# A change to a kernel

A Trainium2 kernel in Tile. Each change is traced through the code before it is run; then its result is given, and at the end why.

## The inputs

From the reference program:

~~~python
D_MODEL = 1024
BATCH = 1
SEQ = 512
DEPTH = 2
HEAD_DIM = 64
ROT_DIM = HEAD_DIM // 4
ROPE_THETA = 500000.0
NORM_EPS = 1e-6
D_FF = 2816
MOBA_HEADS = 8
MOBA_BLOCK = 256
MOBA_TOPK = 3
MOBA_Q_CHUNK = 64
MOBA_WIDTH = MOBA_HEADS * HEAD_DIM
GMLP_GROUPS = 8
GMLP_GROUP_DIM = 64
GMLP_CHUNK = 128
GMLP_WIDTH = GMLP_GROUPS * GMLP_GROUP_DIM
EVEN_IN = 3 * MOBA_WIDTH + 2 * GMLP_WIDTH
EVEN_OUT = MOBA_WIDTH + GMLP_WIDTH
DIFF_HEADS = 8
DIFF_QK_DIM = HEAD_DIM
DIFF_V_DIM = 2 * HEAD_DIM
DIFF_QK_WIDTH = DIFF_HEADS * 2 * DIFF_QK_DIM
DIFF_WIDTH = DIFF_HEADS * DIFF_V_DIM
ODD_IN = 2 * DIFF_QK_WIDTH + DIFF_WIDTH
DIFF_Q_BLOCK = 128
N_EVEN = (DEPTH + 1) // 2
N_ODD = DEPTH // 2
kernel_name = 'hybrid_moba_gmlp_diffattn_macaron'
_gather_blocks = jax.vmap(jax.vmap(lambda tab, idx: tab[idx]))
_drawn_inputs = setup_inputs
def setup_inputs(seed: int = 0) -> dict:
    key = jax.random.key(seed)
    ks = iter(jax.random.split(key, 32))
    nrm = lambda shape, scale: jax.random.normal(next(ks), shape, jnp.float32) * scale
    gain = lambda shape: 1.0 + nrm(shape, 0.02)
    return {
        'x': nrm((BATCH, SEQ, D_MODEL), 1.0),
        'ffn_pre_norm': gain((DEPTH, D_MODEL)),
        'ffn_pre_w_gate': nrm((DEPTH, D_MODEL, D_FF), D_MODEL ** -0.5),
        'ffn_pre_w_up': nrm((DEPTH, D_MODEL, D_FF), D_MODEL ** -0.5),
        'ffn_pre_w_down': nrm((DEPTH, D_FF, D_MODEL), D_FF ** -0.5),
        'mix_norm': gain((DEPTH, D_MODEL)),
        'ffn_post_norm': gain((DEPTH, D_MODEL)),
        'ffn_post_w_gate': nrm((DEPTH, D_MODEL, D_FF), D_MODEL ** -0.5),
        'ffn_post_w_up': nrm((DEPTH, D_MODEL, D_FF), D_MODEL ** -0.5),
        'ffn_post_w_down': nrm((DEPTH, D_FF, D_MODEL), D_FF ** -0.5),
        'even_w_in': nrm((N_EVEN, D_MODEL, EVEN_IN), D_MODEL ** -0.5),
        'even_w_out': nrm((N_EVEN, EVEN_OUT, D_MODEL), EVEN_OUT ** -0.5),
        'gmlp_ln_g': gain((N_EVEN, GMLP_GROUPS, GMLP_GROUP_DIM)),
        'gmlp_ln_b': nrm((N_EVEN, GMLP_GROUPS, GMLP_GROUP_DIM), 0.02),
        'gmlp_w_s': nrm((N_EVEN, GMLP_GROUPS, GMLP_CHUNK, GMLP_CHUNK), GMLP_CHUNK ** -0.5),
        'gmlp_b_s': 1.0 + nrm((N_EVEN, GMLP_GROUPS, GMLP_CHUNK), 0.02),
        'odd_w_in': nrm((N_ODD, D_MODEL, ODD_IN), D_MODEL ** -0.5),
        'odd_w_out': nrm((N_ODD, DIFF_WIDTH, D_MODEL), DIFF_WIDTH ** -0.5),
        'diff_lambda_q1': nrm((N_ODD, DIFF_QK_DIM), 0.1),
        'diff_lambda_k1': nrm((N_ODD, DIFF_QK_DIM), 0.1),
        'diff_lambda_q2': nrm((N_ODD, DIFF_QK_DIM), 0.1),
        'diff_lambda_k2': nrm((N_ODD, DIFF_QK_DIM), 0.1),
        'diff_subln_g': gain((N_ODD, DIFF_V_DIM)),
        'final_norm': gain((D_MODEL,)),
    }
def setup_inputs(seed=0):
    import zlib
    import numpy as np
    out = dict(_drawn_inputs(seed))
    spreads = {}
    factors = {'ffn_pre_norm': 4.38,
     'mix_norm': 2.799,
     'ffn_post_norm': 5.684,
     'gmlp_ln_g': 21.991,
     'gmlp_ln_b': 22.312,
     'gmlp_b_s': 6.495,
     'diff_lambda_q2': 2.931,
     'diff_subln_g': 56.296,
     'final_norm': 8.488}
    for name, (base, spread) in spreads.items():
        noise = np.random.default_rng([zlib.crc32(name.encode()), seed]).standard_normal(out[name].shape)
        drawn = base * np.exp(spread * noise) if base else spread * noise
        out[name] = __import__('jax').numpy.asarray(drawn.astype(out[name].dtype))
    for name, factor in factors.items():
        out[name] = (out[name] * factor).astype(out[name].dtype)
    return out
~~~

## The kernel

This version passes the check below.

~~~python
import math
from contextlib import ExitStack
import numpy as np
import concourse.bass as bass
import concourse.tile as tile
from concourse import mybir
from concourse.masks import make_identity
from concourse._compat import with_exitstack
F32 = mybir.dt.float32
F32R = mybir.dt.float32r
I32 = mybir.dt.int32
AF = mybir.ActivationFunctionType
OP = mybir.AluOpType
AX = mybir.AxisListType
P = 128
T = 512
D = 1024
KT = D // P
TT = T // P
FF = 2816
NF = FF // P
HF = NF // 2
EPS = 1e-6
BIG = 3.0e38
LAMBDA_INIT = 0.8 - 0.6 * math.exp(-0.3 * 1)
@with_exitstack
def trunk_kernel(ctx: ExitStack, tc: tile.TileContext, a, out):
    nc = tc.nc
    const = ctx.enter_context(tc.tile_pool(name="const", bufs=1))
    act = ctx.enter_context(tc.tile_pool(name="act", bufs=1))
    wp = ctx.enter_context(tc.tile_pool(name="wp", bufs=3))
    sm = ctx.enter_context(tc.tile_pool(name="sm", bufs=2))
    ps = ctx.enter_context(tc.tile_pool(name="ps", bufs=8, space=bass.MemoryType.PSUM))
    def bank(name):
        return ps.tile([P, 512], F32, name=name, tag="bank")
    BUFS = {"h": 23, "qk": 12, "tmp": 6, "row": 4}
    def t2k(tag, name, dt=F32):
        return act.tile([P, T], dt, name=name, tag=tag, bufs=BUFS[tag])
    def tmp(name, dt=F32):
        return t2k("tmp", name, dt)
    RAW, SPLIT, AHEAD = 3, 3, 2
    class Stream:
        def __init__(self):
            self.slots, self.chunks, self.pend = [], [], {}
            self.loaded, self.halves, self.cur = [], [], 0
        def add(self, srcs, fn):
            first = len(self.chunks)
            self.chunks += srcs
            self.slots.append((first, len(self.chunks), fn))
        def later(self, n, fn):
            self.pend.setdefault(self.cur + n, []).append(fn)
        def load_to(self, n):
            while len(self.loaded) < min(n, len(self.halves) + RAW, len(self.chunks)):
                src = self.chunks[len(self.loaded)]
                raw = wp.tile([P, src.shape[1]], F32, name="w_raw", tag="raw", bufs=RAW)
                nc.scalar.dma_start(raw, src)
                self.loaded.append(raw)
        def split_to(self, n):
            while len(self.halves) < min(n, len(self.chunks)):
                self.load_to(len(self.halves) + 1)
                raw = self.loaded[len(self.halves)]
                hi = wp.tile(raw.shape, F32R, name="w_hi", tag="whi", bufs=SPLIT)
                lo = wp.tile(raw.shape, F32R, name="w_lo", tag="wlo", bufs=SPLIT)
                nc.scalar.activation(hi, raw, AF.Copy)
                nc.vector.tensor_sub(lo, raw, hi.bitcast(F32))
                self.halves.append((hi, lo))
        def run(self):
            for i, (first, end, fn) in enumerate(self.slots):
                self.split_to(end)
                self.load_to(end + AHEAD)
                if i + 1 < len(self.slots):
                    self.split_to(self.slots[i + 1][1])
                self.step()
                fn(*self.halves[first:end])
            self.drain()
        def step(self):
            self.cur += 1
            for aux in self.pend.pop(self.cur, ()):
                aux()
        def drain(self):
            while self.pend:
                self.step()
    st = Stream()
    def mm3(o, sh, sl, mh, ml, first, last):
        nc.tensor.matmul(o, sh, mh, start=first, stop=False)
        nc.tensor.matmul(o, sh, ml, start=False, stop=False)
        nc.tensor.matmul(o, sl, mh, start=False, stop=last)
    x = [act.tile([P, T], F32, name=f"x{k}", tag=f"x{k}") for k in range(KT)]
    gains = const.tile([P, 7, KT], F32, name="gains")
    nc.scalar.dma_start(gains, a["gains"])
    ident = const.tile([P, P], F32, name="ident")
    make_identity(nc, ident)
    ones1 = const.tile([P, 1], F32, name="ones1")
    nc.vector.memset(ones1, 1.0)
    def rsqrt(dst, src, scale, n):
        v = sm.tile([P, n], F32, name="rs_v")
        nc.vector.tensor_scalar(v, src, scale, EPS, op0=OP.mult, op1=OP.add)
        h = sm.tile([P, n], I32, name="rs_h")
        nc.vector.tensor_scalar(h, v.bitcast(I32), 1, None, op0=OP.arith_shift_right)
        y = sm.tile([P, n], I32, name="rs_y")
        nc.vector.tensor_scalar(y, h, -1.0, float(0x5F3759DF), op0=OP.mult, op1=OP.add)
        y = y.bitcast(F32)
        for it in range(3):
            t = sm.tile([P, n], F32, name="rs_t")
            nc.vector.scalar_tensor_tensor(t, y, -0.5, y, op0=OP.mult, op1=OP.mult)
            nc.vector.tensor_mul(t, t, v)
            z = dst if it == 2 else sm.tile([P, n], F32, name="rs_z")
            nc.vector.scalar_tensor_tensor(z, t, 1.5, y, op0=OP.add, op1=OP.mult)
            y = z
    class Norm:
        def __init__(self, idx):
            self.idx = idx
            self.hi, self.lo = {}, {}
            self.acc = None
        def gain(self, k):
            return gains[:, self.idx, k:k + 1]
        def split(self, k):
            g = self.gain(k)
            hi = act.tile([P, T], F32R, name=f"xh{k}", tag=f"xh{k}")
            lo = act.tile([P, T], F32R, name=f"xl{k}", tag=f"xl{k}")
            nc.scalar.activation(hi, x[k], AF.Copy, scale=g)
            nc.vector.scalar_tensor_tensor(lo, x[k], g, hi.bitcast(F32), op0=OP.mult, op1=OP.subtract)
            self.hi[k], self.lo[k] = hi, lo
        def square(self, k, by_act=False):
            if k == KT - 1:
                self.sq = t2k("row", "sq")
                nc.scalar.activation(self.sq, x[k], AF.Square)
                return
            new = self.acc is None
            if new:
                self.acc = t2k("row", "acc")
            sq = self.acc if new else tmp("sq")
            if by_act:
                nc.scalar.activation(sq, x[k], AF.Square)
            else:
                nc.gpsimd.tensor_mul(sq, x[k], x[k])
            if not new:
                nc.gpsimd.tensor_add(self.acc, self.acc, sq)
        def feed(self, k):
            self.split(k)
            self.square(k)
        def sums(self):
            pc = bank("pc")
            for t in range(TT):
                s = slice(t * P, (t + 1) * P)
                nc.tensor.matmul(pc[:, t:t + 1], self.acc[:, s], ones1, start=True, stop=False)
                nc.tensor.matmul(pc[:, t:t + 1], self.sq[:, s], ones1, start=False, stop=True)
            self.col = sm.tile([P, TT], F32, name="rcol", bufs=2)
            rsqrt(self.col, pc[:, :TT], 1.0 / D, TT)
        def spread(self, keep_psum=False):
            self.row = bcast_row(self.col, "R", keep_psum)
        def finish_soon(self):
            st.later(1, self.sums)
            st.later(2, self.spread)
    def bcast_row(col, name, keep_psum=False):
        pr = bank("pr")
        for t in range(TT):
            nc.tensor.transpose(pr[:, t * P:(t + 1) * P], col[:, t:t + 1].to_broadcast([P, P]), ident)
        if keep_psum:
            return pr
        row = t2k("row", name)
        nc.scalar.activation(row, pr, AF.Copy)
        return row
    def split(src, name, tag):
        hi, lo = t2k(tag, name + "h", F32R), t2k(tag, name + "l", F32R)
        nc.scalar.activation(hi, src, AF.Copy)
        nc.vector.tensor_sub(lo, src, hi.bitcast(F32))
        return hi, lo
    def project(b, w, norm, ks=range(KT)):
        for k in ks:
            s = slice(k * P, (k + 1) * P)
            mm3(b, w[0][:, s], w[1][:, s], norm.hi[k], norm.lo[k], k == 0, k == KT - 1)
    def ffn(which, norm, feed):
        gu, wd = a[f"gu{which}"], a[f"wd{which}"]
        H = {}
        def product(f, pg, pu):
            g = tmp("g")
            nc.vector.tensor_mul(g, pg, norm.row)
            nc.scalar.activation(g, g, AF.Silu)
            u = tmp("u")
            nc.vector.tensor_mul(u, pu, norm.row)
            nc.vector.tensor_mul(u, u, g)
            H[f] = split(u, "h", "h")
        def first(wg, wu):
            norm.finish_soon()
            pg, pu = bank("pg"), bank("pu")
            for ks in (range(KT - 1), range(KT - 1, KT)):
                for b, w in ((pg, wg), (pu, wu)):
                    project(b, w, norm, ks)
            st.later(2, lambda: product(0, pg, pu))
        banks = {}
        def gate(f):
            def fn(w):
                banks[f] = bank("pg")
                project(banks[f], w, norm)
            return fn
        def up(f):
            def fn(w):
                b = bank("pu")
                project(b, w, norm)
                product(f, banks[f], b)
            return fn
        def down(half, d, f0, f1):
            def fn(w):
                if f0 == 0:
                    banks["y"] = bank("py")
                py = banks["y"]
                for f in range(f0, f1):
                    s = slice((f - f0) * P, (f - f0 + 1) * P)
                    h = H[half * HF + f]
                    mm3(py, w[0][:, s], w[1][:, s], h[0], h[1], f == 0, f == HF - 1)
                if f1 == HF:
                    nc.vector.scalar_tensor_tensor(x[d], py, 0.5, x[d], op0=OP.mult, op1=OP.add)
                    if half == 1:
                        feed(d)
            return fn
        for half in range(2):
            for f in range(half * HF, (half + 1) * HF):
                if f == 0:
                    st.add([gu[f, 0], gu[f, 1]], first)
                else:
                    st.add([gu[f, 0]], gate(f))
                    st.add([gu[f, 1]], up(f))
            for d in range(KT):
                for f0, f1 in ((0, 6), (6, HF)):
                    st.add([wd[half, d][:, f0 * P:f1 * P]], down(half, d, f0, f1))
    def out_proj(w, halves, hi, lo, feed):
        py = {}
        def mul(d, ws, ks):
            for k in ks:
                s = slice(((d % 2) * 4 + k % 4) * P, ((d % 2) * 4 + k % 4 + 1) * P)
                mm3(py[d], ws[0][:, s], ws[1][:, s], hi[k], lo[k],
                    k == halves[0][0], k == halves[1][-1])
        def done(d):
            nc.vector.tensor_add(x[d], py[d], x[d])
            feed(d)
        def begin(p):
            def fn(ws):
                for d in (2 * p, 2 * p + 1):
                    py[d] = bank("py")
                    mul(d, ws, halves[0])
            return fn
        def end(p):
            def fn(ws):
                for d in (2 * p, 2 * p + 1):
                    mul(d, ws, halves[1])
                    done(d)
            return fn
        def end_early(wa, wb):
            done_ks = {d: [] for d in range(4)}
            for k in halves[1]:
                for d in range(4):
                    if k in hi:
                        mul(d, (wa, wb)[d // 2], [k])
                        done_ks[d].append(k)
                st.step()
            st.drain()
            for d in range(4):
                mul(d, (wa, wb)[d // 2], [k for k in halves[1] if k not in done_ks[d]])
                done(d)
        st.add([w[0, 0]], begin(0))
        st.add([w[1, 0]], begin(1))
        st.add([w[0, 1], w[1, 1]], end_early)
        for p in (2, 3):
            st.add([w[p, 0]], begin(p))
            st.add([w[p, 1]], end(p))
    mask = const.tile([P, 512], F32, name="mask")
    nc.gpsimd.memset(mask, 0.0)
    nc.gpsimd.affine_select(mask[:, 384:], mask[:, 384:], pattern=[[-1, P]], compare_op=OP.is_ge,
                            fill=-BIG, base=0, channel_multiplier=1)
    NSW = 2
    swaps = []
    for i in range(NSW):
        t = const.tile([P, T], F32, name=f"swap{i}")
        nc.gpsimd.memset(t, 0.0)
        swaps.append(t)
    n_swap = [0]
    def rope_tables(norm):
        both = []
        for n in range(2):
            t = t2k("row", "rope")
            nc.scalar.dma_start(t, a["rope"][:, n])
            nc.gpsimd.tensor_mul(t, t, norm.row)
            both.append(t)
        return both
    def rotated(pq, tables):
        cr, sr = tables
        raw = tmp("raw")
        nc.scalar.activation(raw, pq, AF.Copy)
        sw = swaps[n_swap[0] % NSW]
        n_swap[0] += 1
        for h in (0, 64):
            nc.sync.dma_start(sw[h:h + 8], raw[h + 8:h + 16])
            nc.sync.dma_start(sw[h + 8:h + 16], raw[h:h + 8])
        q = tmp("q")
        nc.vector.tensor_mul(q, pq, cr)
        nc.gpsimd.tensor_mul(sw, sw, sr)
        nc.gpsimd.tensor_add(q, q, sw)
        hi, lo = tmp("qh", F32R), tmp("ql", F32R)
        nc.scalar.activation(hi, q, AF.Copy)
        nc.vector.tensor_sub(lo, q, hi.bitcast(F32))
        return hi, lo
    class Pair:
        def __init__(self):
            self.QS, self.KH, self.KL = [], [], []
        def q(self, b, tables):
            hi, lo = rotated(b, tables)
            for h in range(2):
                r = slice(h * 64, h * 64 + 64)
                t = t2k("qk", "qs", F32R)
                nc.sync.dma_start(t[0:64].bitcast(F32), hi[r].bitcast(F32))
                nc.sync.dma_start(t[64:128].bitcast(F32), lo[r].bitcast(F32))
                self.QS.append(t)
        def k(self, b, tables):
            hi, lo = rotated(b, tables)
            for h in range(2):
                r = slice(h * 64, h * 64 + 64)
                for src, lst in ((hi, self.KH), (lo, self.KL)):
                    t = t2k("qk", "ks", F32R)
                    nc.sync.dma_start(t[0:64].bitcast(F32), src[r].bitcast(F32))
                    nc.sync.dma_start(t[64:128].bitcast(F32), src[r].bitcast(F32))
                    lst.append(t)
        def scores(self, c, su, o, ebufs):
            nm = sm.tile([P, TT], F32, name="nm")
            es, ss = [], []
            for i in range(TT):
                n = P * (i + 1)
                nn = max(n, 256)
                if i < 2:
                    if i == 0:
                        b = bank("s")
                    s = b[:, i * 256:(i + 1) * 256]
                else:
                    s = bank("s")
                q = self.QS[c][:, i * P:(i + 1) * P]
                nc.tensor.matmul(s[:, :nn], q, self.KH[c][:, :nn], start=True, stop=False)
                nc.tensor.matmul(s[:, :nn], q, self.KL[c][:, :nn], start=False, stop=True)
                ss.append(s)
            for i in range(TT):
                n = P * (i + 1)
                e = act.tile([P, n], F32, name=f"e{i}", tag=f"e{i}", bufs=ebufs)
                nc.vector.tensor_tensor_reduce(e, ss[i][:, :n], mask[:, 512 - n:], -0.125, BIG,
                                               op0=OP.add, op1=OP.min, accum_out=nm[:, i:i + 1])
                nc.scalar.activation(e, e, AF.Exp, bias=nm[:, i:i + 1], scale=-1.0,
                                     accum_out=su[:, o + i:o + i + 1])
                es.append(e)
            return es
    def transposed(probs):
        out_, pts = [], []
        for j in range(TT):
            n = (TT - j) * P
            pt = pts[2][:, 256:] if j == 3 else bank("pt")
            for i in range(j, TT):
                nc.tensor.transpose(pt[:, (i - j) * P:(i - j + 1) * P], probs[i][:, j * P:(j + 1) * P], ident)
            pts.append(pt)
        for j in range(TT):
            n = (TT - j) * P
            pt = pts[j]
            hi = act.tile([P, n], F32 if j == TT - 1 else F32R, name=f"ph{j}", tag=f"ph{j}")
            nc.scalar.activation(hi, pt[:, :n], AF.Copy)
            lo = None
            if j < TT - 1:
                lo = act.tile([P, n], F32R, name=f"pl{j}", tag=f"pl{j}")
                nc.vector.tensor_sub(lo, pt[:, :n], hi.bitcast(F32))
            out_.append((hi, lo))
        return out_
    def attend(v, cols, pt):
        vh, vl, vw = v
        o = bank("o")
        for j in range(TT):
            hi, lo = pt[j]
            oo = o[:, j * P:]
            if j == TT - 1:
                nc.tensor.matmul(oo, vw[:, cols], hi, start=False, stop=True)
            else:
                mm3(oo, vh[j][:, cols], vl[j][:, cols], hi, lo, j == 0, False)
        return o
    def evac_value(t, b, c, vh, vl, vw):
        if t == TT - 1:
            nc.scalar.activation(vw, b, AF.Copy, scale=c)
        else:
            nc.scalar.activation(vh[t], b, AF.Copy, scale=c)
            nc.vector.scalar_tensor_tensor(vl[t], b, c, vh[t].bitcast(F32), op0=OP.mult, op1=OP.subtract)
    def project_tokens(w, norm, begin, evac):
        b = []
        def part(c):
            def fn(ws):
                if c == 0:
                    begin()
                    b.extend(bank("pv") for _ in range(TT))
                for e in range(2):
                    k = 2 * c + e
                    s = slice(e * 512, e * 512 + 512)
                    for t in range(TT):
                        r = slice(t * P, (t + 1) * P)
                        mm3(b[t], norm.hi[k][:, r], norm.lo[k][:, r], ws[0][:, s], ws[1][:, s],
                            k == 0, k == KT - 1)
                if c == 3:
                    evac(b)
            return fn
        for c in range(4):
            st.add([w[c]], part(c))
    def qk_slots(w, norm, tables, pair, hold, after):
        def fn(o):
            def go(ws):
                b = bank("pq")
                project(b, ws, norm)
                def evac():
                    (pair.q if o == 0 else pair.k)(b, tables())
                    if o == 1:
                        after()
                if hold:
                    st.later(hold - o, evac)
                else:
                    evac()
            return go
        st.add([w[0]], fn(0))
        st.add([w[1]], fn(1))
    def even_mixer(norm, feed):
        mh, ml = {}, {}
        box = {}
        wsh, wsl = [], []
        gh, gl, cen, u = {}, {}, {}, {}
        s2 = sm.tile([P, TT, 8], F32, name="ln_s2", bufs=1)
        rs = sm.tile([P, TT, 8], F32, name="ln_rs", bufs=1)
        def begin():
            norm.finish_soon()
            st.later(3, lambda: box.update(rope=rope_tables(norm)))
            for c in range(2):
                ws = tmp("ws")
                nc.scalar.dma_start(ws, a["ws"][:, c * T:(c + 1) * T])
                v = ws.rearrange("p (g t) -> p g t", t=P)
                nc.gpsimd.affine_select(v, v, pattern=[[0, 4], [1, P]], compare_op=OP.is_ge, fill=0.0,
                                        base=0, channel_multiplier=-1)
                hi, lo = split(ws, "ws", "qk")
                wsh.append(hi)
                wsl.append(lo)
            for n, src in (("lng", a["ln"][0]), ("lnb", a["ln"][1])):
                box[n] = act.tile([P, T], F32, name=n, tag="e3", bufs=EB)
                nc.scalar.dma_start(box[n], src)
            bs = act.tile([P, T], F32, name="bs", tag="e3", bufs=EB)
            nc.scalar.dma_start(bs, a["bs"])
            box["bs"] = bs.rearrange("p (m t) -> p m t", t=P)
        def by_group(g):
            return g.rearrange("p (g d) -> p g d", d=64)
        def evac_gate(b):
            for t in range(TT):
                g = t2k("qk", "gv")
                nc.scalar.activation(g, b[t], AF.Gelu_apprx_tanh, scale=norm.col[:, t:t + 1])
                cen[t] = g
            for t in range(TT):
                st.later(1 + t // 2, lambda t=t: center(t))
            st.later(3, finish_gate)
        def center(t):
            g = cen[t]
            mean = sm.tile([P, 8], F32, name="ln_m")
            nc.vector.tensor_reduce(mean, by_group(g), axis=AX.X, op=OP.add)
            nc.vector.tensor_scalar(mean, mean, 1.0 / 64, None, op0=OP.mult)
            nc.vector.tensor_tensor(by_group(g), by_group(g), mean[:, :, None].to_broadcast([P, 8, 64]),
                                    op=OP.subtract)
            sq = tmp("sq")
            nc.gpsimd.tensor_mul(sq, g, g)
            nc.vector.tensor_reduce(s2[:, t], by_group(sq), axis=AX.X, op=OP.add)
        def finish_gate():
            rsqrt(rs.rearrange("p t g -> p (t g)"), s2.rearrange("p t g -> p (t g)"), 1.0 / 64, TT * 8)
            for t in range(TT):
                g = cen[t]
                nc.vector.tensor_tensor(by_group(g), by_group(g),
                                        rs[:, t, :, None].to_broadcast([P, 8, 64]), op=OP.mult)
                nc.gpsimd.tensor_mul(g, g, box["lng"])
                nc.gpsimd.tensor_add(g, g, box["lnb"])
            st.later(1, lambda: [split_gate(t) for t in range(TT)])
        def split_gate(t):
            gh[t], gl[t] = split(cen[t], "g", "h")
        project_tokens(a["eg"], norm, begin, evac_gate)
        def unit(c):
            def fn(ws):
                b = bank("pu")
                project(b, ws, norm)
                w = t2k("qk", "u")
                nc.vector.tensor_mul(w, b, norm.row)
                nc.scalar.activation(w, w, AF.Gelu_apprx_tanh)
                u[c] = w
            return fn
        for c in range(4):
            st.add([a["eu"][c]], unit(c))
        def mix_group(m):
            s = slice(m * P, (m + 1) * P)
            mix = tmp("mix")
            mixv = mix.rearrange("p (n t) -> p n t", t=P)
            for nn in range(2):
                b = bank("mixp")
                for e in range(2):
                    n = 2 * nn + e
                    w = slice((m % 2) * 256, (m % 2 + 1) * 256)
                    mm3(b[:, e * 256:(e + 1) * 256], gh[n][:, s], gl[n][:, s],
                        wsh[m // 2][:, w], wsl[m // 2][:, w], True, True)
                bv = b.rearrange("p (n g t) -> p n g t", n=2, g=2)
                for h in range(2):
                    r = slice(h * 64, h * 64 + 64)
                    nc.vector.tensor_tensor(mixv[r, 2 * nn:2 * nn + 2], bv[r, :, h],
                                            box["bs"][r, m:m + 1, :].to_broadcast([64, 2, P]), op=OP.add)
            nc.vector.tensor_mul(mix, mix, u[m])
            mh[4 + m], ml[4 + m] = split(mix, "m", "h")
        def begin_values():
            for m in range(4):
                st.later(1 + m, lambda m=m: mix_group(m))
        def evac_values(b):
            vh = [t2k("h", "vh", F32R) for _ in range(TT - 1)]
            vl = [t2k("h", "vl", F32R) for _ in range(TT - 1)]
            vw = t2k("h", "vw")
            for t in range(TT):
                evac_value(t, b[t], norm.col[:, t:t + 1], vh, vl, vw)
            box["v"] = (vh, vl, vw)
        project_tokens(a["ev"], norm, begin_values, evac_values)
        def head(p, pair, h):
            keep = {}
            def s():
                keep["su"] = sm.tile([P, TT], F32, name="su")
                keep["e"] = pair.scores(h, keep["su"], 0, EB)
                su = keep["su"]
                nc.vector.reciprocal(su, su)
                for i, e in enumerate(keep["e"]):
                    nc.gpsimd.tensor_scalar(e, e, su[:, i:i + 1], 0.0, op0=OP.mult, op1=OP.add)
            def t():
                keep["pt"] = transposed(keep["e"])
            def o():
                o_ = attend(box["v"], slice(p * P, (p + 1) * P), keep["pt"])
                if h == 0:
                    mh[p], ml[p] = t2k("h", "mh", F32R), t2k("h", "ml", F32R)
                r = slice(h * 64, h * 64 + 64)
                nc.scalar.activation(mh[p][r], o_[r], AF.Copy)
                nc.vector.tensor_sub(ml[p][r], o_[r], mh[p][r].bitcast(F32))
            st.later(EV[0] + h, s)
            st.later(EV[1] + h, t)
            st.later(EV[2] + h, o)
        for p in range(4):
            pair = Pair()
            qk_slots(a["eqk"][p], norm, lambda: box["rope"], pair, 0,
                     lambda p=p, pair=pair: [head(p, pair, h) for h in range(2)])
        out_proj(a["eo"], ([4, 5, 6, 7], [0, 1, 2, 3]), mh, ml, feed)
    def odd_mixer(norm, feed):
        mh, ml = {}, {}
        box = {}
        def begin():
            norm.finish_soon()
            st.later(2, lambda: box.update(rope=rope_tables(norm)))
            lv = tmp("lv")[:, :256].rearrange("p (n d) -> p n d", d=64)
            nc.scalar.dma_start(lv, a["lam"])
            lp = tmp("lp")[:, :128].rearrange("p (n d) -> p n d", d=64)
            nc.vector.tensor_mul(lp, lv[:, 0:2], lv[:, 2:4])
            ld = sm.tile([P, 2], F32, name="ld", bufs=1)
            nc.vector.tensor_reduce(ld, lp, axis=AX.X, op=OP.add)
            nc.scalar.activation(ld, ld, AF.Exp)
            neg_lam = sm.tile([P, 1], F32, name="neg_lam", bufs=1)
            nc.vector.tensor_sub(neg_lam, ld[:, 1:2], ld[:, 0:1])
            nc.vector.tensor_scalar(neg_lam, neg_lam, -LAMBDA_INIT, None, op0=OP.add)
            sg = sm.tile([P, 1], F32, name="sg", bufs=1)
            nc.scalar.dma_start(sg, a["subg"])
            nc.vector.tensor_scalar(sg, sg, 1.0 - LAMBDA_INIT, None, op0=OP.mult)
            box["neg_lam"], box["sg"] = neg_lam, sg
        def head(h, pair):
            keep = {}
            def s0():
                keep["su"] = sm.tile([P, 2 * TT], F32, name="su2")
                keep["e0"] = pair.scores(0, keep["su"], 0, EB)
            def s1():
                su = keep["su"]
                e0, e1 = keep["e0"], pair.scores(1, su, TT, EB)
                nc.vector.reciprocal(su, su)
                nc.vector.tensor_scalar(su[:, TT:], su[:, TT:], box["neg_lam"], None, op0=OP.mult)
                for i in range(TT):
                    nc.gpsimd.tensor_scalar(e1[i], e1[i], su[:, TT + i:TT + i + 1], 0.0,
                                            op0=OP.mult, op1=OP.add)
                    nc.vector.scalar_tensor_tensor(e0[i], e0[i], su[:, i:i + 1], e1[i],
                                                   op0=OP.mult, op1=OP.add)
            def t():
                keep["pt"] = transposed(keep["e0"])
            def o():
                o_ = attend(box["v", h // 2], slice((h % 2) * P, (h % 2 + 1) * P), keep["pt"])
                keep["o"] = t2k("qk", "o")
                nc.scalar.activation(keep["o"], o_, AF.Copy)
                sq = tmp("sq")
                nc.gpsimd.tensor_mul(sq, keep["o"], keep["o"])
                keep["sq"] = sq
            def c():
                pc = bank("pc")
                for t in range(TT):
                    nc.tensor.matmul(pc[:, t:t + 1], keep["sq"][:, t * P:(t + 1) * P], ones1,
                                     start=True, stop=True)
                keep["col"] = sm.tile([P, TT], F32, name="ocol")
                rsqrt(keep["col"], pc[:, :TT], 1.0 / P, TT)
            def r():
                row = bcast_row(keep["col"], "orow", True)
                on = keep["o"]
                nc.vector.scalar_tensor_tensor(on, on, box["sg"], row, op0=OP.mult, op1=OP.mult)
                mh[h], ml[h] = split(on, "m", "h")
            for n, fn in zip(OD, (s0, s1, t, o, c, r)):
                st.later(n, fn)
        def values(p):
            def fn(wa, wb):
                b = [bank("pv"), bank("pv")]
                for t in range(TT):
                    r = slice(t * P, (t + 1) * P)
                    for k in range(KT):
                        w = (wa, wb)[k // 4]
                        s = slice((k % 4) * 256, (k % 4 + 1) * 256)
                        mm3(b[t // 2][:, (t % 2) * 256:(t % 2 + 1) * 256], norm.hi[k][:, r], norm.lo[k][:, r],
                            w[0][:, s], w[1][:, s], k == 0, k == KT - 1)
                halves = [t2k("h", "v", F32R).rearrange("p (n c) -> p n c", n=2) for _ in range(3)]
                vh = [halves[t][:, 0] for t in range(TT - 1)]
                vl = [halves[t][:, 1] for t in range(TT - 1)]
                vw = t2k("h", "vw")[:, :256]
                for t in range(TT):
                    evac_value(t, b[t // 2][:, (t % 2) * 256:(t % 2 + 1) * 256], norm.col[:, t:t + 1], vh, vl, vw)
                box["v", p] = (vh, vl, vw)
            st.add([a["ov"][p, 0], a["ov"][p, 1]], fn)
        for h in range(8):
            pair = Pair()
            if h == 0:
                n = len(st.slots)
                qk_slots(a["oqk"][h], norm, lambda: box["rope"], pair, 2,
                         lambda h=h, pair=pair: head(h, pair))
                first, end, fn = st.slots[n]
                st.slots[n] = (first, end, lambda ws, fn=fn: (begin(), fn(ws)))
            else:
                qk_slots(a["oqk"][h], norm, lambda: box["rope"], pair, 0,
                         lambda h=h, pair=pair: head(h, pair))
            if h % 2 == 1:
                values(h // 2)
        out_proj(a["oo"], ([0, 1, 2, 3], [4, 5, 6, 7]), mh, ml, feed)
    EB = 3
    EV = (2, 3, 4)
    OD = (2, 3, 4, 5, 6, 7)
    norms = [Norm(i) for i in range(7)]
    for layer in range(2):
        n = norms[3 * layer:3 * layer + 4]
        ffn(2 * layer, n[0], n[1].feed)
        (even_mixer if layer == 0 else odd_mixer)(n[1], n[2].feed)
        if layer == 0:
            ffn(1, n[2], n[3].feed)
    last = norms[6]
    def last_feed(k):
        last.square(k)
        if k < KT - 1:
            nc.scalar.activation(x[k], x[k], AF.Copy, scale=last.gain(k))
    ffn(3, norms[5], last_feed)
    with tc.manual_schedule():
        st.load_to(2)
        for k in range(KT):
            nc.sync.dma_start(x[k], a["xT"][k])
        st.split_to(1)
        for k in range(KT):
            norms[0].split(k)
            if k == 0:
                st.split_to(2)
        for k in range(KT):
            norms[0].square(k, by_act=k % 2 == 1)
        st.run()
        last.sums()
        last.spread(True)
        for n, k in enumerate((0, 4, 1, 5, 2, 6, 3, 7)):
            y = t2k("h", "y")
            if k == KT - 1:
                nc.vector.scalar_tensor_tensor(y, x[k], last.gain(k), last.row, op0=OP.mult, op1=OP.mult)
            else:
                nc.vector.tensor_mul(y, x[k], last.row)
            (nc.sync, nc.scalar)[n % 2].dma_start(out[k], y)
def _stationary(w):
    n = w.shape[1] // P
    return w.reshape(KT, P, n, P).transpose(2, 1, 0, 3).reshape(n, P, KT * P)
def _two(w0, w1):
    return np.stack([_stationary(w0), _stationary(w1)], 1)
def _moving(w):
    return w.reshape(4, 2, P, 512).transpose(0, 2, 1, 3).reshape(4, P, 1024)
def _pairs(w):
    return w.reshape(2, 4, P, 4, 256).transpose(3, 0, 2, 1, 4).reshape(4, 2, P, 1024)
def _out(w, order):
    v = w.reshape(2, 4, P, 4, 2, P).transpose(3, 0, 2, 4, 1, 5).reshape(4, 2, P, 1024)
    return v[:, order]
def _down(w):
    return w.reshape(2, HF, P, KT, P).transpose(0, 3, 2, 1, 4).reshape(2, KT, P, HF * P)
def _rope():
    f32 = np.float32
    inv = (f32(1.0) / (f32(500000.0) ** (np.arange(0, 16, 2, dtype=f32) / f32(16)))).astype(f32)
    ang = (np.arange(T, dtype=f32)[:, None] * inv[None, :]).astype(f32)
    c, s = np.cos(ang).astype(f32).T, np.sin(ang).astype(f32).T
    cos, sin = np.ones((P, T), f32), np.zeros((P, T), f32)
    for h in (0, 64):
        cos[h:h + 8], cos[h + 8:h + 16] = c, c
        sin[h:h + 8], sin[h + 8:h + 16] = -s, s
    return np.stack([cos, sin], 1)
def kernel(**inputs):
    import concourse.bacc as _bacc
    from concourse.bass_utils import run_bass_kernel_spmd as _run
    i = {k: np.asarray(v) for k, v in inputs.items()}
    a = {"xT": i["x"][0].T.reshape(KT, P, T)}
    for which, (layer, name) in enumerate(((0, "pre"), (0, "post"), (1, "pre"), (1, "post"))):
        a[f"gu{which}"] = _two(i[f"ffn_{name}_w_gate"][layer], i[f"ffn_{name}_w_up"][layer])
        a[f"wd{which}"] = _down(i[f"ffn_{name}_w_down"][layer])
    norms = [i["ffn_pre_norm"][0], i["mix_norm"][0], i["ffn_post_norm"][0],
             i["ffn_pre_norm"][1], i["mix_norm"][1], i["ffn_post_norm"][1], i["final_norm"]]
    a["gains"] = np.stack([n.reshape(KT, P).T for n in norms], 1)
    a["rope"] = _rope()
    we = i["even_w_in"][0]
    a["eqk"] = _two(we[:, :512], we[:, 512:1024])
    a["ev"] = _moving(we[:, 1024:1536])
    a["eu"] = _stationary(we[:, 1536:2048])
    a["eg"] = _moving(we[:, 2048:2560])
    a["eo"] = _out(i["even_w_out"][0], [1, 0])
    a["ln"] = np.stack([np.broadcast_to(i[f"gmlp_ln_{n}"][0].reshape(1, 512), (P, 512)) for n in "gb"])
    a["bs"] = np.repeat(i["gmlp_b_s"][0].reshape(4, 2, P).transpose(1, 0, 2).reshape(2, T), 64, axis=0)
    a["ws"] = i["gmlp_w_s"][0].transpose(2, 0, 1).reshape(P, 8 * P)
    wo = i["odd_w_in"][0]
    a["oqk"] = _two(wo[:, :1024], wo[:, 1024:2048])
    a["ov"] = _pairs(wo[:, 2048:])
    a["oo"] = _out(i["odd_w_out"][0], [0, 1])
    a["lam"] = np.broadcast_to(np.stack([i["diff_lambda_q1"][0], i["diff_lambda_q2"][0],
                                         i["diff_lambda_k1"][0], i["diff_lambda_k2"][0]])[None], (P, 4, 64))
    a["subg"] = i["diff_subln_g"][0][:, None]
    nc = _bacc.Bacc("TRN2", target_bir_lowering=False, num_devices=1)
    arrays, aps = {}, {}
    for name, v in a.items():
        v = np.ascontiguousarray(v)
        arrays[f"in_{name}"] = v
        aps[name] = nc.dram_tensor(f"in_{name}", v.shape, mybir.dt.from_np(v.dtype), kind="ExternalInput").ap()
    out = nc.dram_tensor("out", (KT, P, T), F32, kind="ExternalOutput").ap()
    with tile.TileContext(nc) as tc:
        trunk_kernel(tc, aps, out)
    r = _run(nc, [arrays], core_ids=[0])
    y = r.results[0]["out"]
    return np.ascontiguousarray(y.reshape(D, T).T)[None]
~~~

## The check

Each version is built for the chip and then run in the instruction-level simulator with its race detector on. The run must end, and the outputs must be finite and agree with the reference within bounds. A version can fail by a data race, a semaphore race, a deadlock, NaN or inf, wrong values, a read of memory that it has not written, or a refusal by the build. The simulator fills memory that was never written with NaN and refuses most reads of bytes that still belong to an earlier tile. Tile gives a tile its slot at its first write; tiles of one tag take their slots in the order in which the code first writes them, while other ready work may be reordered; a deadlock over slots is found when the kernel is built.

## Change 1, to the kernel above

~~~diff
--- before.py
+++ after.py
@@ -42,7 +42,7 @@
     class Stream:
         def __init__(self):
             self.slots, self.chunks, self.pend = [], [], {}
-            self.loaded, self.halves, self.cur = [], [], 0
+            self.loaded, self.halves, self.cur, self.mids = [], [], 0, []
         def add(self, srcs, fn):
             first = len(self.chunks)
             self.chunks += srcs
@@ -75,10 +75,11 @@
             self.drain()
         def step(self):
             self.cur += 1
-            for aux in self.pend.pop(self.cur, ()):
+            mids, self.mids = self.mids, []
+            for aux in self.pend.pop(self.cur, []) + mids:
                 aux()
         def drain(self):
-            while self.pend:
+            while self.pend or self.mids:
                 self.step()
     st = Stream()
     def mm3(o, sh, sl, mh, ml, first, last):
@@ -283,7 +284,7 @@
             nc.gpsimd.tensor_mul(t, t, norm.row)
             both.append(t)
         return both
-    def rotated(pq, tables):
+    def rotated(pq, tables, place):
         cr, sr = tables
         raw = tmp("raw")
         nc.scalar.activation(raw, pq, AF.Copy)
@@ -296,23 +297,23 @@
         nc.vector.tensor_mul(q, pq, cr)
         nc.gpsimd.tensor_mul(sw, sw, sr)
         nc.gpsimd.tensor_add(q, q, sw)
-        hi, lo = tmp("qh", F32R), tmp("ql", F32R)
-        nc.scalar.activation(hi, q, AF.Copy)
-        nc.vector.tensor_sub(lo, q, hi.bitcast(F32))
-        return hi, lo
+        def finish():
+            hi, lo = tmp("qh", F32R), tmp("ql", F32R)
+            nc.scalar.activation(hi, q, AF.Copy)
+            nc.vector.tensor_sub(lo, q, hi.bitcast(F32))
+            place(hi, lo)
+        st.mids.append(finish)
     class Pair:
         def __init__(self):
             self.QS, self.KH, self.KL = [], [], []
-        def q(self, b, tables):
-            hi, lo = rotated(b, tables)
+        def q(self, hi, lo):
             for h in range(2):
                 r = slice(h * 64, h * 64 + 64)
                 t = t2k("qk", "qs", F32R)
                 nc.sync.dma_start(t[0:64].bitcast(F32), hi[r].bitcast(F32))
                 nc.sync.dma_start(t[64:128].bitcast(F32), lo[r].bitcast(F32))
                 self.QS.append(t)
-        def k(self, b, tables):
-            hi, lo = rotated(b, tables)
+        def k(self, hi, lo):
             for h in range(2):
                 r = slice(h * 64, h * 64 + 64)
                 for src, lst in ((hi, self.KH), (lo, self.KL)):
@@ -406,7 +407,7 @@
                 b = bank("pq")
                 project(b, ws, norm)
                 def evac():
-                    (pair.q if o == 0 else pair.k)(b, tables())
+                    rotated(b, tables(), pair.q if o == 0 else pair.k)
                     if o == 1:
                         after()
                 if hold:
@@ -630,8 +631,8 @@
                 values(h // 2)
         out_proj(a["oo"], ([0, 1, 2, 3], [4, 5, 6, 7]), mh, ml, feed)
     EB = 3
-    EV = (2, 3, 4)
-    OD = (2, 3, 4, 5, 6, 7)
+    EV = (3, 5, 6)
+    OD = (3, 4, 6, 7, 8, 9)
     norms = [Norm(i) for i in range(7)]
     for layer in range(2):
         n = norms[3 * layer:3 * layer + 4]
~~~

### Trace

1. Hunks in order.
 - `Stream.__init__`: adds the list `mids`.
 - `step` runs `pend` for the current step, then the previous `mids`; `drain` also waits for `mids`.
 - `rotated`: splits off `finish` (tags "tmp" `qh`, `ql`) into `st.mids`, with `place` as callback.
 - `Pair.q` and `Pair.k` take `hi, lo`; tag "qk".
 - `qk_slots.evac`: calls `rotated(b, tables(), ...)`.
 - `EV` goes from (2, 3, 4) to (3, 5, 6), and `OD` to (3, 4, 6, 7, 8, 9); these move the tags e0..e3, ph/pl, h, qk and the banks.

2. `step`: does a finish run exactly once? `mids, self.mids = self.mids, []` swaps the list before the aux functions run, so a `rotated` called from a held evac lands in the next step. `pop(self.cur, []) + mids` joins two lists. Each finish runs one step after its `rotated`. The names `hi` and `lo` are local to each `finish`, and `q` and `place` are closed over per call.

3. Are QS and KS filled before `scores`? Number the even qk slots by step: p0 has Q at 0 and K at 1, p1 has 2 and 3, p2 has 4 and 5, p3 has 6 and 7. K of p0 finishes at step 2; its s runs at 1+3 = 4 and 5. In the odd mixer with `hold` 2, both evacs of head 0 run at step 2, their finishes at step 3, and s0 at 5. The lists are full before use.

4. Tag "tmp", 6 slots. The worst place is odd step 3: q of Q0, K0 and Q1 are live, and their raws are already read by the swap DMAs. `qh` and `ql` make five. A strict ring would give `ql` the slot of q0, but the "h" tag of the odd mixer already needs out-of-order reuse: 32 tiles in 23 slots, with the m tiles live until out_proj. So slots come from whatever is free, and five of six fits.

5. Tag "qk", 12 slots. Odd: head 0 takes 6 and head 1's Q takes 2 at step 3, and its K takes 4 at step 4, giving exactly 12. The next claim is Q2 at step 6, after s0 of head 0 (5), s1 of head 0 and s0 of head 1 (6) have read 9 of them. Later peaks, with the `o` tiles, reach 11 at step 10. Even: K of p1 at step 4 follows s of p0 h0, so 9 are live. No shortage.

6. Tags e0..e3, EB = 3. Even: s at 4, 5, 6, 7 and t at 6, 7, 8, 9; at step 6, t of p0 was registered first, so two are live. Odd: e0 of heads 0 and 1 plus e1 of head 1 at step 7 make three, and t of head 0 frees one at 8. This just fits.

7. ph/pl have one slot each. Even o of h0 is at K+6 and t of h1 is also at K+6; `head(p, pair, 0)` registers first, so o precedes t. Odd o of head 0 and t of head 1 both fall on step 9, and head 0 registered first. Ordered correctly.

8. Odd `end_early`. Let n = 0 at the first odd slot; it runs at step 22. r of heads 4 to 7 falls on 20, 22, 25, 27. k = 4 and 5 are in `hi`; k = 6 (cur 24) and k = 7 (cur 25) are not, and are done after `st.drain()`. Here `mh[h], ml[h] = split(...)` writes the whole tile when the key appears, so presence in `hi` means a full tile.

9. Even `end_early`: does presence in `hi` mean the same there? The code is
 `if h == 0: mh[p], ml[p] = t2k(...)`, and then only `mh[p][r]` is written, with r covering 64 partitions. The key appears with h0's o; rows 64:128 come with h1's o, one step later. So the safety depends on timing.

10. The steps: o of (p, h) falls on K + EV[2] + h.
 - Old, EV[2] = 4: p0 5, 6; p1 7, 8; p2 9, 10; p3 11, 12.
 - New, EV[2] = 6: p0 7, 8; p1 9, 10; p2 11, 12; p3 13, 14.
 The out_proj slots are begin(0) at 8, begin(1) at 9, and `end_early` at 10, with halves[1] = [0, 1, 2, 3].

11. Running the loop by hand with the new numbers:
 - k = 0 at cur 10: mh[0] complete (8). `st.step()` gives 11, which creates mh[2], half filled.
 - k = 1 at cur 11: mh[1] complete (10). Step 12 fills mh[2].
 - k = 2 at cur 12: complete. Step 13 runs o of p3 h0: mh[3] and ml[3] are created, rows 0:64 written.
 - k = 3 at cur 13: `3 in hi` is true, so `mul(d, ..., [3])` runs for d = 0..3. Rows 64:128 are due only at step 14, inside the following `st.step()`.
 In the old version mh[3] was complete at 12 and k = 3 ran at cur 13.

12. Does the matmul touch the missing rows? `mm3(py[d], ..., hi[k], lo[k], ...)` takes the whole tile as the moving operand, 128 partitions contracted. Rows 64:128 of mh[3] and ml[3] have no earlier writer under those tiles; the slots previously held the `g` halves, since 8 g, 7 v and 8 m tiles filled all 23. A dependency tracker has no earlier write to wait for, and h1's later write would only wait for the read. So the bytes still belong to an earlier tile on any schedule.

13. Does anything catch it later? k = 3 goes into `done_ks[d]`, so it is not repeated after the drain. Nothing closes this.

14. PSUM during even `end_early`: four `py` banks are held, and each step adds at most 3 score or pt banks and 1 `o`, drained in order; 8 banks suffice. The "h" count stays at 23, and `su`, `su2` and `ocol` with 2 buffers hold.

15. Weighing: slots, banks and order of the deferred split hold up. The certain fault is the k = 3 product in the even `end_early`, which reads rows 64:128 of mh[3]/ml[3] before the second head writes them. The forecast is a refused read of unwritten or earlier-tile bytes; wrong values would follow only if that read were let through.

Verdict before the run: it reads memory that it has not written, or goes out of bounds (chance of passing: 4 in 100).

### Result

The version read memory that it had not written, or went out of bounds.

~~~text
RuntimeError: Attempt to read data for sbuf tensor mh_4306 (id: 703) accessed memory that's potentially conflicting with
  - gh_2972 (line 38, id: 474)
~~~

## Trying a fix

Steps 9 to 12 found this fault: mh_4306 is the even mixer's mh[3], and gh_2972 is the slot's earlier `gh` tile. The repair must make a key in `hi` mean both halves are written, so o should publish the pair only at h == 1, whatever `EV` says.

~~~diff
--- before.py
+++ after.py
@@ -529,8 +529,11 @@
                 o_ = attend(box["v"], slice(p * P, (p + 1) * P), keep["pt"])
                 if h == 0:
-                    mh[p], ml[p] = t2k("h", "mh", F32R), t2k("h", "ml", F32R)
+                    pair.m = t2k("h", "mh", F32R), t2k("h", "ml", F32R)
+                hi, lo = pair.m
                 r = slice(h * 64, h * 64 + 64)
-                nc.scalar.activation(mh[p][r], o_[r], AF.Copy)
-                nc.vector.tensor_sub(ml[p][r], o_[r], mh[p][r].bitcast(F32))
+                nc.scalar.activation(hi[r], o_[r], AF.Copy)
+                nc.vector.tensor_sub(lo[r], o_[r], hi[r].bitcast(F32))
+                if h == 1:
+                    mh[p], ml[p] = hi, lo
             st.later(EV[0] + h, s)
             st.later(EV[1] + h, t)
~~~

At cur 13 the key 3 is absent, so k = 3 is skipped; step 14 fills rows 64:128, and the product runs after the drain, still last with stop set. Keys 0, 1 and 2 are published at 8, 10 and 12, in time. Tile writes keep their order, and the four `py` banks and the weight halves were already held until the final loop or fit their three buffers. What remains is a fault in the odd mixer that this one hid. Chance of passing: 88 in 100.

The patched version passed the check.

The run confirms the cause and that publishing both tiles at h == 1 closes it; the patched version was not run on a chip. The patch cures the fault. It moves the k = 3 product behind step 14, which writes the rows 64:128 that the product reads, so no valid overlap is lost; `EV`, `OD` and the deferred `finish` stay. The try also spoke of a fault in the odd mixer; the run showed none. A completeness test beside `if k in hi` would be another place. "mh_4306 is the even mixer's mh[3]" is likely by the step count, since the name carries no pair index.

## Why change 1 failed

The deciding rule is in the code: `end_early` treats `if k in hi` as "tile k is complete", but in `even_mixer` two `o` calls, one step apart, fill one tile. Before the change only the timing protected this: with `EV = (2, 3, 4)` pair 3 finished at 12, before k = 3 was tested at 13.

On a chip (not run) the code gives harm: k = 3 enters `done_ks` and is never repeated, so stale rows would enter the sums for d = 0 to 3.

The trace in hindsight. The forecast before the first run was right. Steps 9 to 12 decided it, and their numbers recount.

Step 14 is false where it says "each step adds at most 3 score or pt banks and 1 `o`". At step 11 the calls are `o` of pair 2 head 0, `transposed` of pair 2 head 1 and `scores` of pair 3 head 1, which is 1 + 3 + 3 = 7 bank tiles beside four `py`. They fit only because earlier ones are released.

The patched version passed with the same tags, buffer counts and steps, so the "tmp", "qk", e, "h" and bank doubts are settled for build and simulator.

To carry over. When a change delays producers, recount every consumer that polls a dictionary key for readiness, and check that the last partial write comes before the tile is read, either because the key is set only after that write or because the recounted steps put the write before the test of the key.
